# Expert bias matmuls moved from fp32 to a three-part bf16 split, with the bias prefetch deepened by one unit

A Trainium2 kernel in raw Bass, reviewed for correctness before it was run.

## The reference

~~~python
import math
import jax, jax.numpy as jnp
from jax import lax
import numpy as np
D_MODEL = 1024
BATCH = 1
SEQ = 256
DEPTH = 1
DEC_BATCH = 8
DEC_SEQ = 8
PAST_LEN = 2048
PAGE_SIZE = 128
D_MIX = D_MODEL
CONV_W = D_MIX // 2
CONV_GROUPS = 8
CONV_K = 3
LRU_W = D_MIX - CONV_W
LRU_HEADS = 8
LRU_HEAD_DIM = LRU_W // LRU_HEADS
LRU_CONV_K = 4
LRU_C = 8.0
N_EXPERTS = 32
TOP_K = 4
D_FF = D_MODEL
SWIGLU_LIMIT = 7.0
SWIGLU_ALPHA = 1.702
MOE_BLOCK = 128
LN_EPS = 1e-5
RMS_EPS = 1e-6
DEEPNORM_ALPHA = (2.0 * DEPTH) ** 0.25
DEEPNORM_BETA = (8.0 * DEPTH) ** -0.25
IN_COLS = 3 * CONV_W + 2 * LRU_W
kernel_name = "hybrid_conv_rglru_moe_decoder_step"
def _layer_norm(x, g, b):
    xf = x.astype(jnp.float32)
    mu = jnp.mean(xf, axis=-1, keepdims=True)
    var = jnp.mean(jnp.square(xf - mu), axis=-1, keepdims=True)
    y = (xf - mu) * lax.rsqrt(var + LN_EPS) * g.astype(jnp.float32) + b.astype(jnp.float32)
    return y.astype(x.dtype)
def _rms_norm(x, g):
    xf = x.astype(jnp.float32)
    y = xf * lax.rsqrt(jnp.mean(jnp.square(xf), axis=-1, keepdims=True) + RMS_EPS) * g.astype(jnp.float32)
    return y.astype(x.dtype)
def _causal_dwconv(u, buf, w):
    k = w.shape[0]
    s = u.shape[1]
    full = jnp.concatenate([buf.astype(u.dtype), u], axis=1)
    y = full[:, 0:s] * w[0]
    for j in range(1, k):
        y = y + full[:, j:j + s] * w[j]
    return y, full[:, -(k - 1):]
def _lin_comb(left, right):
    a1, b1 = left
    a2, b2 = right
    return a1 * a2, a2 * b1 + b2
def _rg_lru(xr, h0, wa, ba, wi, bi, lam):
    bsz, s, _ = xr.shape
    xh = xr.reshape(bsz, s, LRU_HEADS, LRU_HEAD_DIM)
    r = jax.nn.sigmoid(jnp.einsum('bshi,hij->bshj', xh, wa).reshape(bsz, s, LRU_W) + ba)
    i = jax.nn.sigmoid(jnp.einsum('bshi,hij->bshj', xh, wi).reshape(bsz, s, LRU_W) + bi)
    log_a = (-LRU_C * r.astype(jnp.float32)) * jax.nn.softplus(-lam.astype(jnp.float32))
    a = jnp.exp(log_a)
    mult = jnp.sqrt(-jnp.expm1(2.0 * log_a))
    bvals = (xr * i).astype(jnp.float32) * mult
    a_cum, b_cum = lax.associative_scan(_lin_comb, (a, bvals), axis=1)
    h = a_cum * h0.astype(jnp.float32)[:, None, :] + b_cum
    return h.astype(xr.dtype), h[:, -1].astype(xr.dtype)
def _mixer(x, buf_a, buf_b, h0, w_in, conv_a_w, conv_b_w, conv_b_b,
           lru_wa, lru_ba, lru_wi, lru_bi, lru_lambda, gn_a, gn_b, w_out):
    u = x @ w_in
    xa, gate_b, gate_c, xl, gl = jnp.split(u, [CONV_W, 2 * CONV_W, 3 * CONV_W, 3 * CONV_W + LRU_W], axis=-1)
    ya, new_a = _causal_dwconv(gate_c * xa, buf_a, conv_a_w)
    ya = gate_b * ya
    xc, new_b = _causal_dwconv(xl, buf_b, conv_b_w)
    xc = xc + conv_b_b
    h, h_last = _rg_lru(xc, h0, lru_wa, lru_ba, lru_wi, lru_bi, lru_lambda)
    yb = h * jax.nn.gelu(gl)
    mix = jnp.concatenate([_rms_norm(ya, gn_a), _rms_norm(yb, gn_b)], axis=-1) @ w_out
    return mix, new_a, new_b, h_last
def _moe(x, router_w, router_b, wg, bg, wu, bu, wd, bd):
    shp = x.shape
    xt = x.reshape(-1, D_MODEL)
    t = xt.shape[0]
    logits = (xt @ router_w + router_b).astype(jnp.float32)
    top_v, top_i = lax.top_k(logits, TOP_K)
    gate = jax.nn.softmax(top_v, axis=-1)
    n_assign = t * TOP_K
    flat_e = top_i.reshape(-1)
    flat_tok = jnp.repeat(jnp.arange(t, dtype=jnp.int32), TOP_K)
    flat_w = gate.reshape(-1)
    order = jnp.argsort(flat_e)
    sorted_e = flat_e[order]
    counts = jnp.bincount(flat_e, length=N_EXPERTS)
    padded = (counts + MOE_BLOCK - 1) // MOE_BLOCK * MOE_BLOCK
    start = jnp.cumsum(counts) - counts
    pend = jnp.cumsum(padded)
    pstart = pend - padded
    rank = jnp.arange(n_assign, dtype=jnp.int32) - start[sorted_e]
    dest = pstart[sorted_e] + rank
    n_blocks = -(-n_assign // MOE_BLOCK) + N_EXPERTS
    p = n_blocks * MOE_BLOCK
    tok_buf = jnp.full((p,), t, dtype=jnp.int32).at[dest].set(flat_tok[order])
    w_buf = jnp.zeros((p,), jnp.float32).at[dest].set(flat_w[order])
    block_start = jnp.arange(n_blocks, dtype=jnp.int32) * MOE_BLOCK
    block_expert = jnp.minimum(jnp.searchsorted(pend, block_start, side='right'), N_EXPERTS - 1)
    x_pad = jnp.concatenate([xt, jnp.zeros((1, D_MODEL), xt.dtype)], axis=0)
    xb = x_pad[tok_buf].reshape(n_blocks, MOE_BLOCK, D_MODEL)
    def expert_block(args):
        xblk, e = args
        g = xblk @ wg[e] + bg[e]
        up = xblk @ wu[e] + bu[e]
        g = jnp.minimum(g, SWIGLU_LIMIT)
        up = jnp.clip(up, -SWIGLU_LIMIT, SWIGLU_LIMIT)
        glu = g * jax.nn.sigmoid(SWIGLU_ALPHA * g)
        return ((up + 1.0) * glu) @ wd[e] + bd[e]
    yb = lax.map(expert_block, (xb, block_expert))
    out = jnp.zeros((t + 1, D_MODEL), jnp.float32).at[tok_buf].add(
        yb.reshape(p, D_MODEL).astype(jnp.float32) * w_buf[:, None])
    return out[:t].astype(x.dtype).reshape(shp)
def _layer(x, buf_a, buf_b, h0, w_in, conv_a_w, conv_b_w, conv_b_b, lru_wa, lru_ba, lru_wi, lru_bi,
           lru_lambda, gn_a, gn_b, w_out, ln1_g, ln1_b, router_w, router_b,
           exp_w_gate, exp_b_gate, exp_w_up, exp_b_up, exp_w_down, exp_b_down, ln2_g, ln2_b):
    mix, new_a, new_b, h_last = _mixer(x, buf_a, buf_b, h0, w_in, conv_a_w, conv_b_w, conv_b_b,
                                       lru_wa, lru_ba, lru_wi, lru_bi, lru_lambda, gn_a, gn_b, w_out)
    x = _layer_norm(DEEPNORM_ALPHA * x + mix, ln1_g, ln1_b)
    ff = _moe(x, router_w, router_b, exp_w_gate, exp_b_gate, exp_w_up, exp_b_up, exp_w_down, exp_b_down)
    x = _layer_norm(DEEPNORM_ALPHA * x + ff, ln2_g, ln2_b)
    return x, new_a, new_b, h_last
def setup_inputs(seed: int = 0) -> dict:
    key = jax.random.key(seed)
    ks = jax.random.split(key, 32)
    f32 = jnp.float32
    nrm = lambda k, shp, sc: jax.random.normal(k, shp, f32) * sc
    a0 = jax.random.uniform(ks[12], (DEPTH, LRU_W), f32, 0.9, 0.999)
    return {
        "x_prompt": nrm(ks[0], (BATCH, SEQ, D_MODEL), 1.0),
        "x_sample": nrm(ks[1], (DEC_BATCH, DEC_SEQ, D_MODEL), 1.0),
        "state_conv_a": nrm(ks[2], (DEPTH, DEC_BATCH, CONV_K - 1, CONV_W), 1.0),
        "state_conv_b": nrm(ks[3], (DEPTH, DEC_BATCH, LRU_CONV_K - 1, LRU_W), 1.0),
        "state_lru_h": nrm(ks[4], (DEPTH, DEC_BATCH, LRU_W), 0.5),
        "w_in": nrm(ks[5], (DEPTH, D_MODEL, IN_COLS), D_MODEL ** -0.5),
        "conv_a_w": nrm(ks[6], (DEPTH, CONV_K, CONV_W), CONV_K ** -0.5),
        "conv_b_w": nrm(ks[7], (DEPTH, LRU_CONV_K, LRU_W), LRU_CONV_K ** -0.5),
        "conv_b_b": nrm(ks[8], (DEPTH, LRU_W), 0.02),
        "lru_wa": nrm(ks[9], (DEPTH, LRU_HEADS, LRU_HEAD_DIM, LRU_HEAD_DIM), LRU_HEAD_DIM ** -0.5),
        "lru_ba": nrm(ks[10], (DEPTH, LRU_W), 0.1),
        "lru_wi": nrm(ks[11], (DEPTH, LRU_HEADS, LRU_HEAD_DIM, LRU_HEAD_DIM), LRU_HEAD_DIM ** -0.5),
        "lru_bi": nrm(ks[13], (DEPTH, LRU_W), 0.1),
        "lru_lambda": jnp.log(a0) - jnp.log1p(-a0),
        "gn_a": 1.0 + nrm(ks[14], (DEPTH, CONV_W), 0.02),
        "gn_b": 1.0 + nrm(ks[15], (DEPTH, LRU_W), 0.02),
        "w_out": nrm(ks[16], (DEPTH, D_MIX, D_MODEL), DEEPNORM_BETA * D_MIX ** -0.5),
        "ln1_g": 1.0 + nrm(ks[17], (DEPTH, D_MODEL), 0.02),
        "ln1_b": nrm(ks[18], (DEPTH, D_MODEL), 0.02),
        "router_w": nrm(ks[19], (DEPTH, D_MODEL, N_EXPERTS), D_MODEL ** -0.5),
        "router_b": nrm(ks[20], (DEPTH, N_EXPERTS), 0.01),
        "exp_w_gate": nrm(ks[21], (DEPTH, N_EXPERTS, D_MODEL, D_FF), D_MODEL ** -0.5),
        "exp_b_gate": nrm(ks[22], (DEPTH, N_EXPERTS, D_FF), 0.02),
        "exp_w_up": nrm(ks[23], (DEPTH, N_EXPERTS, D_MODEL, D_FF), D_MODEL ** -0.5),
        "exp_b_up": nrm(ks[24], (DEPTH, N_EXPERTS, D_FF), 0.02),
        "exp_w_down": nrm(ks[25], (DEPTH, N_EXPERTS, D_FF, D_MODEL), DEEPNORM_BETA * D_FF ** -0.5),
        "exp_b_down": nrm(ks[26], (DEPTH, N_EXPERTS, D_MODEL), 0.02),
        "ln2_g": 1.0 + nrm(ks[27], (DEPTH, D_MODEL), 0.02),
        "ln2_b": nrm(ks[28], (DEPTH, D_MODEL), 0.02),
    }
def reference(x_prompt, x_sample, state_conv_a, state_conv_b, state_lru_h,
              w_in, conv_a_w, conv_b_w, conv_b_b, lru_wa, lru_ba, lru_wi, lru_bi, lru_lambda,
              gn_a, gn_b, w_out, ln1_g, ln1_b, router_w, router_b,
              exp_w_gate, exp_b_gate, exp_w_up, exp_b_up, exp_w_down, exp_b_down, ln2_g, ln2_b):
    xp = x_prompt
    xs = x_sample
    pa, pb, ph, sa, sb, sh = [], [], [], [], [], []
    for l in range(DEPTH):
        w = (w_in[l], conv_a_w[l], conv_b_w[l], conv_b_b[l], lru_wa[l], lru_ba[l], lru_wi[l], lru_bi[l],
             lru_lambda[l], gn_a[l], gn_b[l], w_out[l], ln1_g[l], ln1_b[l], router_w[l], router_b[l],
             exp_w_gate[l], exp_b_gate[l], exp_w_up[l], exp_b_up[l], exp_w_down[l], exp_b_down[l],
             ln2_g[l], ln2_b[l])
        zb_a = jnp.zeros((xp.shape[0], CONV_K - 1, CONV_W), xp.dtype)
        zb_b = jnp.zeros((xp.shape[0], LRU_CONV_K - 1, LRU_W), xp.dtype)
        zh = jnp.zeros((xp.shape[0], LRU_W), xp.dtype)
        xp, na, nb, nh = _layer(xp, zb_a, zb_b, zh, *w)
        pa.append(na); pb.append(nb); ph.append(nh)
        xs, na, nb, nh = _layer(xs, state_conv_a[l], state_conv_b[l], state_lru_h[l], *w)
        sa.append(na); sb.append(nb); sh.append(nh)
    prompt_conv_a = jnp.stack(pa)
    prompt_conv_b = jnp.stack(pb)
    prompt_lru_h = jnp.stack(ph)
    sample_conv_a = jnp.stack(sa)
    sample_conv_b = jnp.stack(sb)
    sample_lru_h = jnp.stack(sh)
    return (xp, xs, prompt_conv_a, prompt_conv_b, prompt_lru_h, sample_conv_a, sample_conv_b, sample_lru_h)
_drawn_inputs = setup_inputs
def setup_inputs(seed=0):
    import zlib
    import numpy as np
    out = dict(_drawn_inputs(seed))
    spreads = {}
    factors = {'gn_a': 3.496,
     'gn_b': 3.107,
     'exp_b_gate': 8.0,
     'exp_b_up': 8.0,
     'exp_b_down': 6.406,
     'ln2_g': 9.642,
     'ln2_b': 8.505,
     'router_b': 3.718}
    for name, (base, spread) in spreads.items():
        noise = np.random.default_rng([zlib.crc32(name.encode()), seed]).standard_normal(out[name].shape)
        drawn = base * np.exp(spread * noise) if base else spread * noise
        out[name] = __import__('jax').numpy.asarray(drawn.astype(out[name].dtype))
    for name, factor in factors.items():
        out[name] = (out[name] * factor).astype(out[name].dtype)
    return out
~~~

## The kernel before

This version passed the check below.

Parts that the change does not touch are left out, as marked.

~~~python
import math
from contextlib import ExitStack
import concourse.bass as bass
from concourse import mybir
P = 128
D = 1024
CH = D // P
SEQ = 256
NB, DS = 8, 8
T = SEQ + NB * DS
TILES = [(0, 128), (128, 128), (256, 64)]
CW = 512
CT = CW // P
HIST = 3
SEG = HIST + DS
S0 = HIST + SEQ
FW = S0 + NB * SEG
OW = FW - HIST
NE, TOPK = 32, 4
UT = 64
MAXU = NE + T * TOPK // UT
TABW = MAXU + 1
HALF = D // 2
SLOTW = 4 * D
NSLOT = 6
ALPHA = 2.0 ** 0.25
LIMIT, SWISH = 7.0, 1.702
LN_EPS, RMS_EPS = 1e-5, 1e-6
LRU_C = 8.0
GELU_A, GELU_B = 0.044715, math.sqrt(2.0 / math.pi)
ROW_WA, ROW_WB, ROW_CB, ROW_BA, ROW_BI, ROW_LAM, ROW_GA, ROW_GB = 0, 3, 7, 8, 9, 10, 11, 12
ROW_SA, ROW_SB, ROW_H0, ROWS = 13, 29, 53, 61
OUT_PA, OUT_PB, OUT_PH, OUT_SA, OUT_SB, OUT_SH, OUTS = 0, 2, 5, 6, 22, 46, 54
IN_GROUPS = [(3, 3), (4, 4), (2, 5), (0, 3), (1, 4)]
LRU_BANKS = [(4, 5), (6, 1), (0, 0)]
CONV_BANKS = [(2, 3), (4, 5), (0, 0)]
LOGIT_BANKS = [1, 7, 3]
SUM_BANKS = [(5, 6), (7, 4), (1, 1)]
SUM_ORDER = (0, 2, 1)
PRIOR = [0, 0, 0, 3, 2, 2]
def hybrid_layer(nc, a):
    fp32, bf16 = mybir.dt.float32, mybir.dt.bfloat16
    i32, u32 = mybir.dt.int32, mybir.dt.uint32
    ALU, ACT, AX = mybir.AluOpType, mybir.ActivationFunctionType, mybir.AxisListType
    with ExitStack() as ctx:
        def sb(name, shape, dt=fp32):
            return ctx.enter_context(nc.sbuf_tensor(name, shape, dt))
        def sem(name):
            return ctx.enter_context(nc.semaphore(name))
        ring = sb("ring", [P, NSLOT, SLOTW])
        x = sb("x", [P, 3, D])
        xT = sb("xT", [P, CH, T])
        ident = sb("ident", [P, P])
        ones = sb("ones", [P, P])
        ones_bf = sb("ones_bf", [P, P], bf16)
        earlier_bf = sb("earlier_bf", [P, P], bf16)
        four_ident = sb("four_ident", [P, NE])
        half_sel = sb("half_sel", [2, P])
        iota_i = sb("iota_i", [P, P], i32)
        iota_e = sb("iota_e", [P, NE])
        unit_base = sb("unit_base", [P, TABW])
        unit_steps = sb("unit_steps", [P, T // UT - 1])
        iota_s = sb("iota_s", [P, UT])
        part_1 = sb("part_1", [P, 1])
        router_w = sb("router_w", [P, CH, NE])
        router_b = sb("router_b", [P, NE])
        ln_g = sb("ln_g", [P, D])
        ln_b = sb("ln_b", [P, D])
        stats = sb("stats", [P, 3, 12])
        mean_var = sb("mean_var", [P, 3, 2])
        rstd = sb("rstd", [P, 3])
        shift = sb("shift", [P, 3])
        unit_expert = sb("unit_expert", [1, TABW], i32)
        units_through = sb("units_through", [1, NE], i32)
        last_unit = sb("last_unit", [1, 1], i32)
        AREA = 15600
        area = sb("area", [P, AREA])
        at = [0]
        def carve(parts, *dims, dt=fp32):
            n = math.prod(dims)
            v = area[0:parts, at[0]:at[0] + n]
            at[0] += n
            assert at[0] <= AREA, at[0]
            if dt != fp32:
                v = v.bitcast(dt)
            if len(dims) == 2:
                v = v.rearrange("p (a b) -> p a b", b=dims[1])
            elif len(dims) == 3:
                v = v.rearrange("p (a b c) -> p a b c", b=dims[1], c=dims[2])
            return v
        xl_pad = carve(P, CT, FW)
        cv_pad = carve(P, CT, FW)
        xc = carve(P, CT, OW)
        decay = carve(P, CT, OW)
        drive = carve(P, CT, OW)
        mult = carve(P, CT, OW)
        gate_c = carve(P, CT, T)
# ... lines 98 to 106 left out
        wa_bd = carve(P, CT, P)
        wi_bd = carve(P, CT, P)
        rms = carve(P, 6)
        states = carve(P, CT, 64)
        states_out = carve(OUTS, CW)
        mixer_end = at[0]
        mixT = sb("mixT", [P, CH, T])
        at[0] = 0
        total = carve(P, 3, D)
        logit_part = carve(P, 3, P)
        logits = carve(P, 3, NE)
        top_v = carve(P, 3, 8)
        top_i = carve(P, 3, 8)
        top_f = carve(P, 3, TOPK)
        gates = carve(P, 3, TOPK)
        gsum = carve(P, 6)
        onehot = carve(P, 3, TOPK * NE)
        chosen_f = carve(P, 3, NE)
        more = carve(P, NE, T // UT - 1)
        n_more = carve(P, NE)
        ends = carve(P, NE + 1)
        pos = carve(P, 3, NE)
        place = carve(P, 3, NE)
        gate_of = carve(P, 3, NE)
        member = carve(P, 3, UT)
        gated = carve(P, 3, P)
        spread = carve(P, T)
        picked = carve(P, 3, TOPK * NE)
        ended = carve(P, NE)
        expert_col = carve(P, 1)
        x_rows = carve(P, HALF)
        xTu = carve(P, HALF)
        hTu = carve(P, HALF)
        g_min = carve(P, HALF)
        up_clip = carve(P, HALF)
        sig = carve(P, HALF)
        hid = carve(P, HALF)
        y_rows = carve(P, HALF)
        bias_rows = carve(2, 3, HALF)
        chosen = sb("chosen", [P, 3, NE], bf16)
        bank = [ctx.enter_context(nc.psum_tensor(f"bank{i}", [P, 512], fp32)) for i in range(8)]
        S = {n: sem(n) for n in (
            "first_cols params_in gatew_in router_in ln1_in ln2_in "
            "ident_ok four_ok consts_ok pads_ok bd_zero hist_ok "
            "xt_psum xt_dve xt_act chan_psum chan_ok lam_abs lam_exp lam_w lam_ln lam_ok "
            "proj_done xl_ok gl_ok c_ok bank_dve plain_ok xc_ok gates_psum sig_ok gelu_in gelu_t ath_ok one_m mult_ok "
            "x_scaled h_ok sqb_ok rmsb_psum rmsb_in rmsb_ok yb_ok conv_ok gained_ok sqa_ok rmsa_psum rmsa_in rmsa_ok "
            "cv_ok states_ok states_psum states_sb states_dma "
            "lru_psum lru_left out_psum resid_ok centred_ok var_ok rstd_ok shift_ok norm_ok scaled_ok "
            "x1t_psum x1t_act part_psum part_ok logit_psum top_ok exp_ok chosen_ok zero_ok rank_psum "
            "expert_col_ok expert_psum tab_ok gu_bias_in gu_bias_used down_bias_in down_bias_used "
            "gate_done gate_free up_done up_free sig_done glu_ok hid_ok "
            "member_ok gathered rows_ok xu_psum xu_ok hu_psum hu_ok y_done y_ok "
            "gated_ok spread_psum spread_ok combined total_ok "
            "ln2_centred ln2_var ln2_rstd ln2_norm out_dma dve_step act_step pool_step").split()}
        slot_loaded = [sem(f"slot_loaded{i}") for i in range(NSLOT)]
        x_in, x1_ok, ln2_ok = ([sem(f"{n}{t}") for t in range(3)] for n in ("x_in", "x1_ok", "ln2_ok"))
        half_used = [sem(f"half_used{m}") for m in range(3)]
        product_done = ["gate_done", "up_done", "y_done"]
        block = ctx.enter_context(nc.Block())
        w_in_v = a["w_in"][0].rearrange("(c p) n -> p c n", p=P)
        w_out_v = a["w_out"][0].rearrange("(c p) n -> p c n", p=P)
        experts = [a["exp_w_gate"][0], a["exp_w_up"][0], a["exp_w_down"][0]]
        biases = [a["exp_b_gate"][0], a["exp_b_up"][0], a["exp_b_down"][0]]
        def slot_src(s, e):
            m = experts[s // 2]
            rows = m[e, (s % 2) * HALF:(s % 2 + 1) * HALF, :] if isinstance(e, int) else \
                m[bass.ds(e, 1), (s % 2) * HALF:(s % 2 + 1) * HALF, :].rearrange("o k n -> (o k) n")
            return rows.rearrange("(c p) n -> p c n", p=P)
        def slot(s):
            return ring[:, s, :].rearrange("p (c n) -> p c n", n=D)
        def sample_cols(v_, j):
            w_ = v_[:, j, S0:OW]
            return bass.AP(tensor=w_.tensor, offset=w_.offset, ap=[w_.ap[0], (SEG, NB), (1, DS)])
        @block.sync
        def _(sp):
            for t, (t0, n) in enumerate(TILES):
                src = a["x_prompt"][0, t0:t0 + n, :] if t < 2 else a["x_sample"].rearrange("b s d -> (b s) d")
                sp.dma_start(x[0:n, t, :], src).then_inc(x_in[t], 16)
            for i, (g, s) in enumerate(IN_GROUPS[:3]):
                first_col = g * CW
                if i == 0:
                    first_col += 2 * P
                    sp.dma_start(ring[:, s, :].rearrange("p (c n) -> p c n", n=CW)[:, :, 0:2 * P],
                                 w_in_v[:, :, g * CW:first_col]).then_inc(S["first_cols"], 16)
                if i == 1:
                    sp.wait_ge(S["params_in"], 16 * 11)
                sp.dma_start(ring[:, s, :].rearrange("p (c n) -> p c n", n=CW)[:, :, first_col - g * CW:CW],
                             w_in_v[:, :, first_col:(g + 1) * CW]).then_inc(slot_loaded[s], 16)
            for s in range(3):
# ... lines 197 to 204 left out
            sp.dma_start(slot(3), w_out_v[:, 0:CT, :]).then_inc(slot_loaded[3], 16)
            for s, done, count in ((4, "proj_done", 5 * CT), (5, "lru_psum", 3), (3, "out_psum", 3)):
                sp.wait_ge(S[done], count)
                sp.dma_start(slot(s), slot_src(s, 0)).then_inc(slot_loaded[s], 16)
            for t in range(3):
                sp.wait_ge(x1_ok[t], 1)
            for v, name in ((ln_g, "ln2_g"), (ln_b, "ln2_b")):
                sp.dma_start(v[:, :], a[name].partition_broadcast(P).rearrange("p o n -> p (o n)"))\
                    .then_inc(S["ln2_in"], 16)
            sp.wait_ge(S["tab_ok"], 1)
            def expert_load(e, before):
                used = sp.value_load(units_through[0:1, before], min_val=1, max_val=MAXU)
                for s in range(NSLOT):
                    sp.wait_ge(half_used[s // 2] if s % 2 == 0 else S[product_done[s // 2]], used)
                    sp.dma_start(slot(s), slot_src(s, e)).then_inc(slot_loaded[s], 16)
            expert_load(1, slice(0, 1))
            with sp.Fori(2, NE) as e:
                expert_load(e, bass.ds(e - 1, 1))
            for t in (1, 0, 2):
                t0, n = TILES[t]
                sp.wait_ge(ln2_ok[t], 1)
                dst = a["y_prompt"][0, t0:t0 + n, :] if t < 2 else a["y_sample"].rearrange("b s d -> (b s) d")
                sp.dma_start(dst, total[0:n, t, :]).then_inc(S["out_dma"], 16)
            sp.wait_ge(S["out_dma"], 48)
            sp.wait_ge(S["states_dma"], 96)
        @block.gpsimd
        def _(pool):
            g = nc.gpsimd
            step = [0]
            def settle(ins):
                step[0] += 1
                ins.then_inc(S["pool_step"], 1)
                pool.wait_ge(S["pool_step"], step[0])
            settle(g.memset(ident[:, :], 0.0))
            g.affine_select(out=ident[:, :], in_=ident[:, :], compare_op=ALU.not_equal, fill=1.0, base=0,
                            pattern=[[-1, P]], channel_multiplier=1).then_inc(S["ident_ok"], 1)
            g.memset(ones[:, :], 1.0).then_inc(S["consts_ok"], 1)
            settle(g.memset(ones_bf[:, :], 1.0))
            g.affine_select(out=earlier_bf[:, :], in_=ones_bf[:, :], compare_op=ALU.is_gt, fill=0.0, base=0,
                            pattern=[[1, P]], channel_multiplier=-1).then_inc(S["consts_ok"], 1)
            pool.wait_ge(S["consts_ok"], 2)
            settle(g.affine_select(out=half_sel[:, :], in_=ones[0:2, :], compare_op=ALU.is_ge, fill=0.0,
                                   base=0, pattern=[[1, P]], channel_multiplier=-UT))
            g.affine_select(out=half_sel[:, :], in_=half_sel[:, :], compare_op=ALU.is_ge, fill=0.0,
                            base=UT - 1, pattern=[[-1, P]], channel_multiplier=UT).then_inc(S["consts_ok"], 1)
            settle(g.iota(iota_i[:, :], pattern=[[1, P]], base=0, channel_multiplier=0))
            g.tensor_copy(iota_e[:, :], iota_i[:, 0:NE]).then_inc(S["consts_ok"], 1)
            g.tensor_copy(iota_s[:, :], iota_i[:, 0:UT]).then_inc(S["consts_ok"], 1)
            g.tensor_scalar(unit_steps[:, :], iota_i[:, 1:T // UT], UT, None, ALU.mult).then_inc(S["consts_ok"], 1)
            pool.wait_ge(S["consts_ok"], 6)
            settle(g.iota(iota_i[:, 0:TABW], pattern=[[UT, TABW]], base=1, channel_multiplier=0))
            settle(g.tensor_copy(unit_base[:, :], iota_i[:, 0:TABW]))
            settle(g.iota(iota_i[:, 0:1], pattern=[[1, 1]], base=1, channel_multiplier=1))
            g.tensor_copy(part_1[:, :], iota_i[:, 0:1]).then_inc(S["consts_ok"], 1)
            pool.wait_ge(S["chan_ok"], 1)
            samples = slice(S0, FW)
            for j in range(CT):
                last = g.tensor_copy(
                    xl_pad[:, j, samples].rearrange("p (b s) -> p b s", s=SEG)[:, :, 0:3],
                    chan[:, j, ROW_SB:ROW_SB + 3 * NB].rearrange("p (b k) -> p b k", k=3))
                last = g.tensor_copy(
                    cv_pad[:, j, samples].rearrange("p (b s) -> p b s", s=SEG)[:, :, 1:3],
                    chan[:, j, ROW_SA:ROW_SA + 2 * NB].rearrange("p (b k) -> p b k", k=2))
                last.then_inc(S["hist_ok"], 1)
            def put(col, n, src):
                return g.tensor_copy(states[:, :, col:col + n], src)
            def put_samples(j, col, n, src, first_col):
                return g.tensor_copy(
                    states[:, j, col:col + n * NB].rearrange("p (b k) -> p b k", k=n),
                    src.rearrange("p (b s) -> p b s", s=SEG)[:, :, first_col:first_col + n])
            pool.wait_ge(S["xl_ok"], CT)
            put(OUT_PB, 3, xl_pad[:, :, S0 - 3:S0])
            for j in range(CT):
                put_samples(j, OUT_SB, 3, xl_pad[:, j, samples], SEG - 3)
            pool.wait_ge(S["h_ok"], 1)
            put(OUT_PH, 1, xc[:, :, SEQ - 1:SEQ])
            for j in range(CT):
                g.tensor_copy(states[:, j, OUT_SH:OUT_SH + NB], xc[:, j, S0 + DS - 1:OW:SEG])
            pool.wait_ge(S["cv_ok"], 4 * 2)
            put(OUT_PA, 2, cv_pad[:, :, S0 - 2:S0])
            for j in range(CT):
                last = put_samples(j, OUT_SA, 2, cv_pad[:, j, samples], SEG - 2)
            last.then_inc(S["states_ok"], 1)
            pool.wait_ge(S["ln1_in"], 32)
            pool.wait_ge(S["norm_ok"], 1)
            settle(g.tensor_tensor(x[:, 0, :], x[:, 0, :], ln_g[:, :], ALU.mult))
            g.tensor_tensor(x[:, 0, :], x[:, 0, :], ln_b[:, :], ALU.add).then_inc(x1_ok[0], 1)
            def bias_load(e, m, s):
                src = biases[m][e, :].rearrange("(h n) -> h n", h=2) if isinstance(e, int) else \
                    biases[m][bass.ds(e, 1), :].rearrange("o (h n) -> (o h) n", h=2)
                pool.dma_start(bias_rows[:, m, :], src).then_inc(S[s], 16)
            pool.wait_ge(S["states_dma"], 96)
            bias_load(0, 0, "gu_bias_in")
            bias_load(0, 1, "gu_bias_in")
            bias_load(0, 2, "down_bias_in")
            pool.wait_ge(S["tab_ok"], 1)
            n_unit = pool.value_load(units_through[0:1, NE - 1:NE], min_val=NE, max_val=MAXU)
            with pool.Fori(0, n_unit) as u:
                e = pool.value_load(unit_expert[0:1, bass.ds(u + 1, 1)], min_val=0, max_val=NE - 1)
                pool.wait_ge(S["tab_ok"], 1)
                pool.wait_ge(S["gu_bias_used"], u + 1)
                bias_load(e, 0, "gu_bias_in")
                bias_load(e, 1, "gu_bias_in")
                pool.wait_ge(S["tab_ok"], 1)
                pool.wait_ge(S["down_bias_used"], u + 1)
                bias_load(e, 2, "down_bias_in")
            pool.wait_ge(S["gu_bias_in"], n_unit * 32 + 32)
            pool.wait_ge(S["down_bias_in"], n_unit * 16 + 16)
            pool.wait_ge(S["ln2_in"], 32)
            pool.wait_ge(S["ln2_norm"], 1)
            settle(g.tensor_tensor(total[:, 0, :], total[:, 0, :], ln_g[:, :], ALU.mult))
            g.tensor_tensor(total[:, 0, :], total[:, 0, :], ln_b[:, :], ALU.add).then_inc(ln2_ok[0], 1)
        @block.scalar
        def _(act):
            s_ = nc.scalar
            step = [0]
            def settle(ins):
                step[0] += 1
                ins.then_inc(S["act_step"], 1)
                act.wait_ge(S["act_step"], step[0])
            for row, name, n in ((ROW_WA, "conv_a_w", 3), (ROW_WB, "conv_b_w", 4)):
                act.dma_start(params[row:row + n, :], a[name][0]).then_inc(S["params_in"], 16)
            for row, name in ((ROW_CB, "conv_b_b"), (ROW_BA, "lru_ba"), (ROW_BI, "lru_bi"), (ROW_LAM, "lru_lambda"),
                              (ROW_GA, "gn_a"), (ROW_GB, "gn_b")):
                act.dma_start(params[row:row + 1, :], a[name]).then_inc(S["params_in"], 16)
            act.dma_start(params[ROW_SA:ROW_SB, :], a["state_conv_a"][0].rearrange("b k c -> (b k) c"))\
                .then_inc(S["params_in"], 16)
            act.dma_start(params[ROW_SB:ROW_H0, :], a["state_conv_b"][0].rearrange("b k c -> (b k) c"))\
                .then_inc(S["params_in"], 16)
            act.dma_start(params[ROW_H0:ROWS, :], a["state_lru_h"][0]).then_inc(S["params_in"], 16)
            act.wait_ge(S["bd_zero"], 1)
            for dst, name in ((wa_bd, "lru_wa"), (wi_bd, "lru_wi")):
                for odd in range(2):
                    act.dma_start(dst[64 * odd:64 * odd + 64, :, 64 * odd:64 * odd + 64],
                                  a[name][0].rearrange("(j two) i o -> two i j o", two=2)[odd])\
                        .then_inc(S["gatew_in"], 16)
            act.dma_start(router_w[:, :, :], a["router_w"][0].rearrange("(c p) e -> p c e", p=P))\
                .then_inc(S["router_in"], 16)
            act.dma_start(router_b[:, :], a["router_b"].partition_broadcast(P).rearrange("p o n -> p (o n)"))\
                .then_inc(S["router_in"], 16)
            for v, name in ((ln_g, "ln1_g"), (ln_b, "ln1_b")):
                act.dma_start(v[:, :], a[name].partition_broadcast(P).rearrange("p o n -> p (o n)"))\
                    .then_inc(S["ln1_in"], 16)
            act.wait_ge(S["lam_abs"], 1)
            s_.activation(small[:, 1, :], small[:, 0, :], ACT.Exp, scale=-1.0).then_inc(S["lam_exp"], 1)
            act.wait_ge(S["lam_w"], 1)
# ... lines 351 to 445 left out
            s_.copy(xTu, bank[3][:, :]).then_inc(S["xu_ok"], 1)
            act.wait_ge(S["tab_ok"], 1)
            n_unit = act.value_load(units_through[0:1, NE - 1:NE], min_val=NE, max_val=MAXU)
            with act.Fori(0, n_unit) as u:
                act.wait_ge(S["gate_free"], u + 2)
                s_.activation(sig, g_min, ACT.Sigmoid, scale=SWISH).then_inc(S["sig_done"], 1)
# ... lines 452 to 469 left out
        def _(dve):
# ... lines 471 to 608 left out
            def add_product(t, banks, col, s):
                n = TILES[t][1]
                for h_ in range(2):
                    src = banks[h_][0:n, :] if t < 2 else banks[h_][UT * h_:UT * h_ + UT, :]
                    last = v.scalar_tensor_tensor(x[0:n, t, h_ * 512:(h_ + 1) * 512], src, rms[0:n, col + t:col + t + 1],
                                                  x[0:n, t, h_ * 512:(h_ + 1) * 512], ALU.mult, ALU.add)
                last.then_inc(S[s], 1)
# ... lines 616 to 623 left out
            dve.wait_ge(S["rmsa_ok"], 1)
            def moments(src, t, n, s):
                v.bn_stats(stats[0:n, t, 0:6], src[0:n, t, 0:512])
                settle(v.bn_stats(stats[0:n, t, 6:12], src[0:n, t, 512:1024]))
                settle(v.bn_aggr(mean_var[0:n, t, :], stats[0:n, t, :].rearrange("p (a b) -> p a b", b=6)))
                settle(v.tensor_scalar(rstd[0:n, t:t + 1], mean_var[0:n, t, 1:2], LN_EPS, None, ALU.add))
                v.reciprocal(rstd[0:n, t:t + 1], rstd[0:n, t:t + 1]).then_inc(S[s], 1)
            def offset(t):
                v.scalar_tensor_tensor(shift[:, t:t + 1], mean_var[:, t, 0:1], -1.0, rstd[:, t:t + 1],
                                       ALU.mult, ALU.mult).then_inc(S["shift_ok"], 1)
            def affine(dst, t, n, centred, count, root, s):
                v.scalar_tensor_tensor(dst[0:n, t, :], dst[0:n, t, :], mean_var[0:n, t, 0:1], ln_g[0:n, :],
                                       ALU.subtract, ALU.mult).then_inc(S[centred], 1)
                dve.wait_ge(S[centred], count)
                dve.wait_ge(S[root], t + 1)
                v.scalar_tensor_tensor(dst[0:n, t, :], dst[0:n, t, :], rstd[0:n, t:t + 1], ln_b[0:n, :],
# ... lines 640 to 717 left out
            dve.wait_ge(S["expert_psum"], 1)
            v.tensor_scalar(unit_expert[:, :], bank[7][0:1, 0:TABW], float(NE - 1), None, ALU.min)\
                .then_inc(S["tab_ok"], 1)
            dve.wait_ge(S["tab_ok"], 1)
            dve.wait_ge(S["scaled_ok"], 3)
            dve.sem_inc(S["gate_free"], 1)
            n_last = dve.value_load(last_unit[0:1, 0:1], min_val=NE - 1, max_val=MAXU - 1)
            def add_results(u):
                for i, t in enumerate(SUM_ORDER):
                    n = TILES[t][1]
                    dve.wait_ge(S["combined"], u * 3 + (i + 1))
                    for h_ in range(2):
                        b = bank[SUM_BANKS[t][h_]]
                        src = b[0:n, :] if t < 2 else b[UT * h_:UT * h_ + UT, :]
                        cols = slice(h_ * HALF, (h_ + 1) * HALF)
                        last = v.tensor_tensor(total[0:n, t, cols], src, total[0:n, t, cols], ALU.add)
                    last.then_inc(S["total_ok"], 1)
            def unit(u, next_expert, next_unit):
# ... lines 736 to 748 left out
                gated_members(next_expert)
            second = dve.value_load(unit_expert[0:1, 1:2], min_val=0, max_val=NE - 1)
            unit(0, bass.ds(second, 1), slice(1, 2))
            with dve.Fori(0, n_last) as before:
                e = dve.value_load(unit_expert[0:1, bass.ds(before + 2, 1)], min_val=0, max_val=NE - 1)
                add_results(before)
                unit(before + 1, bass.ds(e, 1), bass.ds(before + 2, 1))
            add_results(n_last)
            dve.wait_ge(S["ln2_in"], 32)
# ... lines 758 to 767 left out
        def _(pe):
            mm = nc.tensor.matmul
            pe.wait_ge(S["ident_ok"], 1)
            for t, (t0, n) in enumerate(TILES):
# ... lines 772 to 784 left out
            def gate_products(j):
                pe.wait_ge(S["xc_ok"], j + 1)
                if j:
                    pe.wait_ge(S["sig_ok"], j)
                mm(bank[4][:, 0:OW], wa_bd[:, j, :], xc[:, j, :], start=True, stop=True)
                mm(bank[5][:, 0:OW], wi_bd[:, j, :], xc[:, j, :], start=True, stop=True)\
                    .then_inc(S["gates_psum"], 1)
            def sum_squares(col, ok, s):
                pe.wait_ge(S[ok], 1)
                for t, (t0, n) in enumerate(TILES):
                    for j in range(CT):
                        last = mm(bank[7][0:n, col + t:col + t + 1], tmp[:, j, t0:t0 + n], ones[:, 0:1],
                                  start=j == 0, stop=j == CT - 1)
                last.then_inc(S[s], 1)
            freed = {1: ("xl_ok", 1), 2: ("gl_ok", 1), 3: ("c_ok", 1), 4: ("cv_ok", 2)}
            seen = [0] * NSLOT
            for gi, (g, s) in enumerate(IN_GROUPS):
                seen[s] += 1
                w = ring[:, s, :].rearrange("p (c n) -> p c n", n=CW)
                for j in range(CT):
# ... lines 805 to 811 left out
                    for c in range(CH):
                        last = mm(bank[j][:, 0:T], w[:, c, j * P:(j + 1) * P], xT[:, c, :],
                                  start=c == 0, stop=c == CH - 1)
                    last.then_inc(S["proj_done"], 1)
# ... lines 816 to 824 left out
            def out_product(t, banks, grp, s):
# ... lines 826 to 828 left out
                for h_, c in sides:
                    out = bank[banks[h_]][0:n, :] if t < 2 else bank[banks[h_]][UT * h_:UT * h_ + UT, :]
                    last = mm(out, mixT[:, grp * CT + c, t0:t0 + n], slot(s)[:, c, h_ * 512:(h_ + 1) * 512],
                              start=c == 0, stop=c == CT - 1, skip_group_check=t == 2)
                return last
            pe.wait_ge(S["yb_ok"], 1)
            pe.wait_ge(slot_loaded[5], 32)
# ... lines 836 to 865 left out
            def router(t):
                t0, n = TILES[t]
                pe.wait_ge(S["x1t_act"], t + 1)
                for c in range(CH):
                    j = c % 4
                    last = mm(bank[LOGIT_BANKS[t]][j * NE:(j + 1) * NE, 0:n], router_w[:, c, :], xT[:, c, t0:t0 + n],
                              start=c < 4, stop=c >= 4, tile_position=(0, j * NE), skip_group_check=True)
                last.then_inc(S["part_psum"], 1)
            def logit_sum(t):
                n = TILES[t][1]
                pe.wait_ge(S["part_ok"], t + 1)
                mm(bank[LOGIT_BANKS[t]][0:n, 0:NE], logit_part[:, t, 0:n], four_ident[:, :], start=True, stop=True)\
                    .then_inc(S["logit_psum"], 1)
            x1t(0)
# ... lines 880 to 889 left out
            for t, (t0, n) in enumerate(TILES):
                for t2 in range(t):
                    mm(bank[6][:, t * NE:(t + 1) * NE], ones_bf[:, :], chosen[:, t2, :],
                       start=t2 == 0, stop=False)
                mm(bank[6][:, t * NE:(t + 1) * NE], earlier_bf[0:n, :], chosen[0:n, t, :],
                   start=t == 0, stop=True)
            for t, (t0, n) in enumerate(TILES):
                last = mm(bank[6][:, 3 * NE:4 * NE], ones_bf[0:n, :], chosen[0:n, t, :],
                          start=t == 0, stop=t == 2)
            last.then_inc(S["rank_psum"], 1)
            def gather():
                for t, (t0, n) in enumerate(TILES):
                    for side in range(2):
                        last = mm(bank[3][side * UT:(side + 1) * UT, :], member[0:n, t, :],
                                  x[0:n, t, side * HALF:(side + 1) * HALF], start=t == 0, stop=t == 2,
                                  skip_group_check=True)
                last.then_inc(S["gathered"], 1)
            def transposed(b, src, s):
                for c in range(4):
                    last = nc.tensor.transpose(bank[b][:, c * P:(c + 1) * P], src[:, c * P:(c + 1) * P], ident[:, :])
                last.then_inc(S[s], 1)
            pe.wait_ge(S["member_ok"], 1)
            gather()
            pe.wait_ge(S["expert_col_ok"], 1)
            mm(bank[7][0:1, 0:TABW], expert_col[0:TABW, :], ident[0:TABW, 0:TABW], start=True, stop=True)\
                .then_inc(S["expert_psum"], 1)
            pe.wait_ge(S["rows_ok"], 1)
            transposed(3, x_rows, "xu_psum")
            pe.wait_ge(S["tab_ok"], 1)
            n_last = pe.value_load(last_unit[0:1, 0:1], min_val=NE - 1, max_val=MAXU - 1)
            def product(b, m, left, s, e, between=None):
                for hf in range(2):
                    pe.wait_ge(slot_loaded[2 * m + hf], e * 16 + 16 * (PRIOR[2 * m + hf] + 1))
                    w = slot(2 * m + hf)
                    for c in range(4):
                        lhsT = left[:, c * P + hf * UT:c * P + hf * UT + UT]
                        end = hf == 1 and c == 3
                        for side in range(2):
                            last = mm(bank[b][side * UT:(side + 1) * UT, :], lhsT,
                                      w[:, c, side * HALF:(side + 1) * HALF], start=False, stop=end,
                                      skip_group_check=True)
                    if hf == 0:
                        last.then_inc(half_used[m], 1)
                        if between:
                            between()
                last.then_inc(S[s], 1)
            def biased(b, m):
                return mm(bank[b][:, :], half_sel[:, :], bias_rows[:, m, :], start=True, stop=False,
                          skip_group_check=True)
            def combine(u):
                pe.wait_ge(S["spread_ok"], u + 1)
                pe.wait_ge(S["y_ok"], u + 1)
                for t in SUM_ORDER:
                    t0, n = TILES[t]
                    for h_ in range(2):
                        b = bank[SUM_BANKS[t][h_]]
                        last = mm(b[0:n, :] if t < 2 else b[UT * h_:UT * h_ + UT, :],
                                  spread[UT * h_:UT * h_ + UT, t0:t0 + n], y_rows[UT * h_:UT * h_ + UT, :],
                                  start=True, stop=True, skip_group_check=True)
                    last.then_inc(S["combined"], 1)
            def unit(u, e, before=None):
                pe.wait_ge(S["xu_ok"], u + 1)
                pe.wait_ge(S["gu_bias_in"], u * 32 + 32)
                pe.wait_ge(S["gate_free"], u + 1)
                biased(0, 0)
                product(0, 0, xTu, "gate_done", e, between=None if before is None else lambda: combine(before))
                if before is not None:
                    pe.wait_ge(S["total_ok"], before * 3 + 2)
                biased(1, 1).then_inc(S["gu_bias_used"], 1)
                product(1, 1, xTu, "up_done", e)
                if before is not None:
                    pe.wait_ge(S["total_ok"], before * 3 + 3)
                pe.wait_ge(S["gated_ok"], u + 1)
                for t, (t0, n) in enumerate(TILES):
                    last = nc.tensor.transpose(bank[5][:, t0:t0 + n], gated[0:n, t, :], ident[0:n, 0:n])
                last.then_inc(S["spread_psum"], 1)
                pe.wait_ge(S["member_ok"], u + 2)
                gather()
                pe.wait_ge(S["down_bias_in"], u * 16 + 16)
                biased(2, 2).then_inc(S["down_bias_used"], 1)
                pe.wait_ge(S["hid_ok"], u + 1)
                transposed(4, hid, "hu_psum")
                pe.wait_ge(S["rows_ok"], u + 2)
                transposed(3, x_rows, "xu_psum")
                pe.wait_ge(S["hu_ok"], u + 1)
                product(2, 2, hTu, "y_done", e)
            unit(0, 0)
            with pe.Fori(0, n_last) as before:
                e = pe.value_load(unit_expert[0:1, bass.ds(before + 1, 1)], min_val=0, max_val=NE - 1)
                unit(before + 1, e, before)
            combine(n_last)
_INS = ["x_prompt", "x_sample", "state_conv_a", "state_conv_b", "state_lru_h", "w_in", "conv_a_w", "conv_b_w",
        "conv_b_b", "lru_wa", "lru_ba", "lru_wi", "lru_bi", "lru_lambda", "gn_a", "gn_b", "w_out", "ln1_g", "ln1_b",
        "router_w", "router_b", "exp_w_gate", "exp_b_gate", "exp_w_up", "exp_b_up", "exp_w_down", "exp_b_down",
        "ln2_g", "ln2_b"]
_OUTS = [("y_prompt", (1, SEQ, D)), ("y_sample", (NB, DS, D)), ("prompt_conv_a", (1, 1, 2, CW)),
         ("prompt_conv_b", (1, 1, 3, CW)), ("prompt_lru_h", (1, 1, CW)), ("sample_conv_a", (1, NB, 2, CW)),
         ("sample_conv_b", (1, NB, 3, CW)), ("sample_lru_h", (1, NB, CW))]
def kernel(**inputs):
    import numpy as np
    import concourse.bacc as bacc
    from concourse.bass_utils import run_bass_kernel_spmd
    nc = bacc.Bacc("TRN2", target_bir_lowering=False, num_devices=1)
    arrays, args = {}, {}
    for name in _INS:
        v = np.ascontiguousarray(inputs[name])
        arrays[f"in_{name}"] = v
        args[name] = nc.dram_tensor(f"in_{name}", v.shape, mybir.dt.from_np(v.dtype), kind="ExternalInput").ap()
    for name, shape in _OUTS:
        args[name] = nc.dram_tensor(f"out_{name}", shape, mybir.dt.float32, kind="ExternalOutput").ap()
    hybrid_layer(nc, args)
    r = run_bass_kernel_spmd(nc, [arrays], core_ids=[0])
    return tuple(r.results[0][f"out_{name}"] for name, _ in _OUTS)
~~~

## The change

The matmul that seeds each expert product with its bias should run in bf16 instead of fp32 without losing precision. GpSimd splits each fp32 bias into a high, a middle and a low bf16 part on partitions 0, 32 and 64. One 66-row bf16 matmul against a matching selector adds the three parts back together in PSUM. The raw bias DMA runs one unit further ahead, so the split overlaps the products; the unit table gains one entry for this.

~~~diff
--- before.py
+++ after.py
@@ -18,9 +18,9 @@
 OW = FW - HIST
 NE, TOPK = 32, 4
 UT = 64
 MAXU = NE + T * TOPK // UT
-TABW = MAXU + 1
+TABW = MAXU + 2
 HALF = D // 2
 SLOTW = 4 * D
 NSLOT = 6
 ALPHA = 2.0 ** 0.25
@@ -55,8 +55,10 @@
         ones_bf = sb("ones_bf", [P, P], bf16)
         earlier_bf = sb("earlier_bf", [P, P], bf16)
         four_ident = sb("four_ident", [P, NE])
         half_sel = sb("half_sel", [2, P])
+        part_sel = sb("part_sel", [66, P], bf16)
+        bias_parts = sb("bias_parts", [66, 3, HALF], bf16)
         iota_i = sb("iota_i", [P, P], i32)
         iota_e = sb("iota_e", [P, NE])
         unit_base = sb("unit_base", [P, TABW])
         unit_steps = sb("unit_steps", [P, T // UT - 1])
@@ -141,9 +143,9 @@
         up_clip = carve(P, HALF)
         sig = carve(P, HALF)
         hid = carve(P, HALF)
         y_rows = carve(P, HALF)
-        bias_rows = carve(2, 3, HALF)
+        bias_rows = carve(34, 3, HALF)
         chosen = sb("chosen", [P, 3, NE], bf16)
         bank = [ctx.enter_context(nc.psum_tensor(f"bank{i}", [P, 512], fp32)) for i in range(8)]
         S = {n: sem(n) for n in (
             "first_cols params_in gatew_in router_in ln1_in ln2_in "
@@ -154,8 +156,9 @@
             "cv_ok states_ok states_psum states_sb states_dma "
             "lru_psum lru_left out_psum resid_ok centred_ok var_ok rstd_ok shift_ok norm_ok scaled_ok "
             "x1t_psum x1t_act part_psum part_ok logit_psum top_ok exp_ok chosen_ok zero_ok rank_psum "
             "expert_col_ok expert_psum tab_ok gu_bias_in gu_bias_used down_bias_in down_bias_used "
+            "parts_zero sel_ok high_ok rest_ok mid_ok gu_split down_split "
             "gate_done gate_free up_done up_free sig_done glu_ok hid_ok "
             "member_ok gathered rows_ok xu_psum xu_ok hu_psum hu_ok y_done y_ok "
             "gated_ok spread_psum spread_ok combined total_ok "
             "ln2_centred ln2_var ln2_rstd ln2_norm out_dma dve_step act_step pool_step").split()}
@@ -250,9 +253,14 @@
             settle(g.iota(iota_i[:, :], pattern=[[1, P]], base=0, channel_multiplier=0))
             g.tensor_copy(iota_e[:, :], iota_i[:, 0:NE]).then_inc(S["consts_ok"], 1)
             g.tensor_copy(iota_s[:, :], iota_i[:, 0:UT]).then_inc(S["consts_ok"], 1)
             g.tensor_scalar(unit_steps[:, :], iota_i[:, 1:T // UT], UT, None, ALU.mult).then_inc(S["consts_ok"], 1)
+            g.memset(bias_parts[:, :, :], 0.0).then_inc(S["parts_zero"], 1)
+            g.memset(part_sel[:, :], 0.0).then_inc(S["parts_zero"], 1)
+            pool.wait_ge(S["parts_zero"], 2)
             pool.wait_ge(S["consts_ok"], 6)
+            for p in (0, 32, 64):
+                g.tensor_copy(part_sel[p:p + 2, :], half_sel[:, :]).then_inc(S["sel_ok"], 1)
             settle(g.iota(iota_i[:, 0:TABW], pattern=[[UT, TABW]], base=1, channel_multiplier=0))
             settle(g.tensor_copy(unit_base[:, :], iota_i[:, 0:TABW]))
             settle(g.iota(iota_i[:, 0:1], pattern=[[1, 1]], base=1, channel_multiplier=1))
             g.tensor_copy(part_1[:, :], iota_i[:, 0:1]).then_inc(S["consts_ok"], 1)
@@ -291,26 +299,56 @@
             g.tensor_tensor(x[:, 0, :], x[:, 0, :], ln_b[:, :], ALU.add).then_inc(x1_ok[0], 1)
             def bias_load(e, m, s):
                 src = biases[m][e, :].rearrange("(h n) -> h n", h=2) if isinstance(e, int) else \
                     biases[m][bass.ds(e, 1), :].rearrange("o (h n) -> (o h) n", h=2)
-                pool.dma_start(bias_rows[:, m, :], src).then_inc(S[s], 16)
+                pool.dma_start(bias_rows[0:2, m, :], src).then_inc(S[s], 16)
             pool.wait_ge(S["states_dma"], 96)
-            bias_load(0, 0, "gu_bias_in")
-            bias_load(0, 1, "gu_bias_in")
+            def load_gu(e):
+                bias_load(e, 0, "gu_bias_in")
+                bias_load(e, 1, "gu_bias_in")
+            def split(m0, m1, count, s):
+                parts, whole, rest = bias_parts[:, m0:m1, :], bias_rows[0:2, m0:m1, :], bias_rows[32:34, m0:m1, :]
+                g.tensor_copy(parts[0:2], whole).then_inc(S["high_ok"], 1)
+                pool.wait_ge(S["parts_zero"], 2)
+                pool.wait_ge(S["high_ok"], count)
+                g.tensor_tensor(rest, whole, parts[0:2], ALU.subtract).then_inc(S["rest_ok"], 1)
+                pool.wait_ge(S["parts_zero"], 2)
+                pool.wait_ge(S["rest_ok"], count)
+                g.tensor_copy(parts[32:34], rest).then_inc(S["mid_ok"], 1)
+                pool.wait_ge(S["parts_zero"], 2)
+                pool.wait_ge(S["mid_ok"], count)
+                g.tensor_tensor(parts[64:66], rest, parts[32:34], ALU.subtract).then_inc(S[s], 1)
+            load_gu(0)
             bias_load(0, 2, "down_bias_in")
+            pool.wait_ge(S["gu_bias_in"], 32)
+            split(0, 2, 1, "gu_split")
+            pool.wait_ge(S["down_bias_in"], 16)
+            split(2, 3, 2, "down_split")
             pool.wait_ge(S["tab_ok"], 1)
             n_unit = pool.value_load(units_through[0:1, NE - 1:NE], min_val=NE, max_val=MAXU)
+            e = pool.value_load(unit_expert[0:1, 1:2], min_val=0, max_val=NE - 1)
+            pool.wait_ge(S["gu_split"], 1)
+            load_gu(e)
+            pool.wait_ge(S["down_split"], 1)
+            bias_load(e, 2, "down_bias_in")
             with pool.Fori(0, n_unit) as u:
-                e = pool.value_load(unit_expert[0:1, bass.ds(u + 1, 1)], min_val=0, max_val=NE - 1)
+                e = pool.value_load(unit_expert[0:1, bass.ds(u + 2, 1)], min_val=0, max_val=NE - 1)
                 pool.wait_ge(S["tab_ok"], 1)
+                pool.wait_ge(S["gu_bias_in"], u * 32 + 64)
                 pool.wait_ge(S["gu_bias_used"], u + 1)
-                bias_load(e, 0, "gu_bias_in")
-                bias_load(e, 1, "gu_bias_in")
+                split(0, 2, u * 2 + 3, "gu_split")
                 pool.wait_ge(S["tab_ok"], 1)
+                pool.wait_ge(S["gu_split"], u + 2)
+                load_gu(e)
+                pool.wait_ge(S["tab_ok"], 1)
+                pool.wait_ge(S["down_bias_in"], u * 16 + 32)
                 pool.wait_ge(S["down_bias_used"], u + 1)
+                split(2, 3, u * 2 + 4, "down_split")
+                pool.wait_ge(S["tab_ok"], 1)
+                pool.wait_ge(S["down_split"], u + 2)
                 bias_load(e, 2, "down_bias_in")
-            pool.wait_ge(S["gu_bias_in"], n_unit * 32 + 32)
-            pool.wait_ge(S["down_bias_in"], n_unit * 16 + 16)
+            pool.wait_ge(S["gu_bias_in"], n_unit * 32 + 64)
+            pool.wait_ge(S["down_bias_in"], n_unit * 16 + 32)
             pool.wait_ge(S["ln2_in"], 32)
             pool.wait_ge(S["ln2_norm"], 1)
             settle(g.tensor_tensor(total[:, 0, :], total[:, 0, :], ln_g[:, :], ALU.mult))
             g.tensor_tensor(total[:, 0, :], total[:, 0, :], ln_b[:, :], ALU.add).then_inc(ln2_ok[0], 1)
@@ -933,9 +971,9 @@
                         if between:
                             between()
                 last.then_inc(S[s], 1)
             def biased(b, m):
-                return mm(bank[b][:, :], half_sel[:, :], bias_rows[:, m, :], start=True, stop=False,
+                return mm(bank[b][:, :], part_sel[:, :], bias_parts[:, m, :], start=True, stop=False,
                           skip_group_check=True)
             def combine(u):
                 pe.wait_ge(S["spread_ok"], u + 1)
                 pe.wait_ge(S["y_ok"], u + 1)
@@ -948,9 +986,9 @@
                                   start=True, stop=True, skip_group_check=True)
                     last.then_inc(S["combined"], 1)
             def unit(u, e, before=None):
                 pe.wait_ge(S["xu_ok"], u + 1)
-                pe.wait_ge(S["gu_bias_in"], u * 32 + 32)
+                pe.wait_ge(S["gu_split"], u + 1)
                 pe.wait_ge(S["gate_free"], u + 1)
                 biased(0, 0)
                 product(0, 0, xTu, "gate_done", e, between=None if before is None else lambda: combine(before))
                 if before is not None:
@@ -964,16 +1002,17 @@
                     last = nc.tensor.transpose(bank[5][:, t0:t0 + n], gated[0:n, t, :], ident[0:n, 0:n])
                 last.then_inc(S["spread_psum"], 1)
                 pe.wait_ge(S["member_ok"], u + 2)
                 gather()
-                pe.wait_ge(S["down_bias_in"], u * 16 + 16)
+                pe.wait_ge(S["down_split"], u + 1)
                 biased(2, 2).then_inc(S["down_bias_used"], 1)
                 pe.wait_ge(S["hid_ok"], u + 1)
                 transposed(4, hid, "hu_psum")
                 pe.wait_ge(S["rows_ok"], u + 2)
                 transposed(3, x_rows, "xu_psum")
                 pe.wait_ge(S["hu_ok"], u + 1)
                 product(2, 2, hTu, "y_done", e)
+            pe.wait_ge(S["sel_ok"], 3)
             unit(0, 0)
             with pe.Fori(0, n_last) as before:
                 e = pe.value_load(unit_expert[0:1, bass.ds(before + 1, 1)], min_val=0, max_val=NE - 1)
                 unit(before + 1, e, before)
~~~

## The check

The check is the build for the chip, then a run in the instruction-level simulator with its race detector on. The run must end, and the outputs must be finite and agree with the reference within bounds. The ways it can end:

A. it passes
B. a data race: two accesses to the same memory (SBUF, PSUM or DRAM) that nothing orders, a PSUM bank conflict among them
C. a semaphore race: a wait that different increments can meet, or an increment or clear that is not ordered with a wait and can change what the wait sees
D. deadlock or hang: instructions wait on each other for ever, whether the build finds the cycle, the simulator stops, or the run times out
E. NaN or inf turns up in an output or on the way
F. wrong values: finite, but they differ from the reference by more than the check allows
G. a read of memory that was never written or still holds another tile's data, or an access out of bounds
H. the build refuses the kernel: no space, an operand or instruction that the hardware rules do not allow, or a check of the builder such as low-precision accumulation
I. the chip stops the program with an error

## The review, before the run

**Counts, gate/up.** `gu_bias_in` is 32 after `load_gu(0)` and 64 after the load before the loop. Each trip adds 32, so trip u's wait for `u * 32 + 64` equals everything issued so far. `gu_split` is 1 before the loop and u+2 after trip u, while PE unit u waits for u+1. Pool waits for `gu_bias_used` up to n_unit, and PE runs units 0 to n_last, which is n_unit units. The tail wait `n_unit * 32 + 64` is exact.

**Counts, down and shared.** `down_bias_in` goes 16, 32, then 16 per trip; the loop waits for `u * 16 + 32` and the tail for `n_unit * 16 + 32`. `high_ok`, `rest_ok` and `mid_ok` each stand at 2 before the loop. The two splits of trip u bring them to 2u+3 and 2u+4, as passed in. Only Pool increments them.

**Cycle.** PE unit u+1 needs Pool's gate/up split of trip u. That needs `gu_bias_used` from unit u and `down_bias_used` from unit u-1. PE's down product of unit u needs only trip u-1. Nothing waits on its own future.

**`bias_rows[0:2]`.** The DMA writes it, and the high copy and first subtract read it. The reload follows `gu_split` or `down_split`, whose increment sits behind waits on `high_ok` and `rest_ok`. Both reads are over by then.

**`bias_rows[32:34]`.** The last subtract reads it. Pool waits for that subtract's `gu_split` or `down_split` before the next split writes those columns.

**`bias_parts`.** PE reads all 66 rows. Both memsets are closed by `parts_zero` at 2. The three part writes reach PE through `high_ok`, `mid_ok` and the final split semaphore. Overwriting waits for `gu_bias_used` or `down_bias_used`. The gate/up increment sits on `biased(1, 1)`, after `biased(0, 0)` on the in-order PE. The Trainium skill's GPSIMD Engine Reference warns that consecutive Pool instructions do not synchronise the Q7 cores; here every dependent step, including 0 to 32 and 32 to 64, has a semaphore wait.

**`part_sel`.** The memset is awaited, `half_sel` is covered by `consts_ok` at 6, and PE waits for `sel_ok` at 3 before unit 0. No selector or bias row is left unwritten, so no NaN enters through 66 contraction rows.

**Area overlay.** `bias_rows` keeps columns 10000 to 11536 of `area` and gains partitions up to 33. The earlier mixer users span these partitions as they span 0 and 1. The same `norm_ok` and `states_dma` waits precede the new writes, and 96 covers all six state DMAs.

**Table.** MAXU is 52 and TABW is 54. Pool's largest index is 51+2 = 53, in bounds. Entries past the last unit are clamped by `float(NE - 1)`, so the spare prefetch reads a valid expert. `expert_col[0:TABW]` stays within 128 partitions.

**Space.** The SBUF allocations total about 210,200 bytes per partition against roughly 212,992 usable. The new tensors cost 3,328. Alignment leaves a small margin. Named semaphores rise from about 128 to 135.

**Operand rules.** Each `tensor_tensor` takes both inputs from one start partition, 0 for the first and 32 for the second; only the output moves. All starts are 0, 32 or 64. The matmul has bf16 on both sides and writes a full fp32 bank with `start=True`; the fp32 products accumulate onto it as before. bf16 matmuls already exist in the rank counts.

**Numerics.** The subtract order is whole minus high, then rest minus middle. Three bf16 parts hold about 24 bits, and the selector is exactly 0 or 1. The half layout matches `half_sel`.

**Least trust.** The GpSimd instructions in `split` deserve it: mixed fp32 and bf16 inputs, and outputs on other partitions than the inputs. No line shown used that on Pool before. The overlay behind omitted lines comes second.

A 86%, B 4%, C 2%, D 2%, E 1%, F 1%, G 1%, H 3%, I 0%.

Forecast: A

## The result

The version failed with a data race.

~~~text
RaceCondition: Serialization hazard (Pool instruction with Q7 core 0 writing SBUF partitions 32-47 then Pool instruction with Q7 core 2 writing SBUF partitions 32-47): the earlier instruction is Pool instruction #20 and engine Pool is only synchronized with Pool instructions through #18 when the current instruction issues; two Q7 cores both reading, or both writing, the same 16 SBUF partitions at the same time can corrupt data and hang the Pool engine (seen on trn2 hardware). Make the Pool engine wait for the earlier instruction's completion before it issues the current one.
Earlier instruction:
I-179 :  PL TensorCopy out=[dt.bfloat16@part_sel_set+4096:[[128, 2], [1, 128]]] in=[dt.float32@half_sel_set:[[128, 2], [1, 128]]]  update:S[sel_ok]++1
Current instruction:
I-181 :  PL Iota out=[dt.int32@iota_i_set:[[128, 128], [1, 54]]] pattern=[[64, 54]] base=1 channel_multiplier=0  update:S[pool_step]++1
~~~

## The repair

A later version passed the same check. Against the failing version:

~~~diff
--- before.py
+++ after.py
@@ -252,20 +252,21 @@
                             base=UT - 1, pattern=[[-1, P]], channel_multiplier=UT).then_inc(S["consts_ok"], 1)
             settle(g.iota(iota_i[:, :], pattern=[[1, P]], base=0, channel_multiplier=0))
             g.tensor_copy(iota_e[:, :], iota_i[:, 0:NE]).then_inc(S["consts_ok"], 1)
             g.tensor_copy(iota_s[:, :], iota_i[:, 0:UT]).then_inc(S["consts_ok"], 1)
             g.tensor_scalar(unit_steps[:, :], iota_i[:, 1:T // UT], UT, None, ALU.mult).then_inc(S["consts_ok"], 1)
             g.memset(bias_parts[:, :, :], 0.0).then_inc(S["parts_zero"], 1)
             g.memset(part_sel[:, :], 0.0).then_inc(S["parts_zero"], 1)
             pool.wait_ge(S["parts_zero"], 2)
             pool.wait_ge(S["consts_ok"], 6)
-            for p in (0, 32, 64):
+            for i, p in enumerate((0, 32, 64)):
                 g.tensor_copy(part_sel[p:p + 2, :], half_sel[:, :]).then_inc(S["sel_ok"], 1)
+                pool.wait_ge(S["sel_ok"], i + 1)
             settle(g.iota(iota_i[:, 0:TABW], pattern=[[UT, TABW]], base=1, channel_multiplier=0))
             settle(g.tensor_copy(unit_base[:, :], iota_i[:, 0:TABW]))
             settle(g.iota(iota_i[:, 0:1], pattern=[[1, 1]], base=1, channel_multiplier=1))
             g.tensor_copy(part_1[:, :], iota_i[:, 0:1]).then_inc(S["consts_ok"], 1)
             pool.wait_ge(S["chan_ok"], 1)
             samples = slice(S0, FW)
             for j in range(CT):
                 last = g.tensor_copy(
                     xl_pad[:, j, samples].rearrange("p (b s) -> p b s", s=SEG)[:, :, 0:3],
@@ -315,42 +316,46 @@
                 pool.wait_ge(S["rest_ok"], count)
                 g.tensor_copy(parts[32:34], rest).then_inc(S["mid_ok"], 1)
                 pool.wait_ge(S["parts_zero"], 2)
                 pool.wait_ge(S["mid_ok"], count)
                 g.tensor_tensor(parts[64:66], rest, parts[32:34], ALU.subtract).then_inc(S[s], 1)
             load_gu(0)
             bias_load(0, 2, "down_bias_in")
             pool.wait_ge(S["gu_bias_in"], 32)
             split(0, 2, 1, "gu_split")
+            pool.wait_ge(S["gu_split"], 1)
             pool.wait_ge(S["down_bias_in"], 16)
             split(2, 3, 2, "down_split")
             pool.wait_ge(S["tab_ok"], 1)
             n_unit = pool.value_load(units_through[0:1, NE - 1:NE], min_val=NE, max_val=MAXU)
             e = pool.value_load(unit_expert[0:1, 1:2], min_val=0, max_val=NE - 1)
             pool.wait_ge(S["gu_split"], 1)
             load_gu(e)
             pool.wait_ge(S["down_split"], 1)
             bias_load(e, 2, "down_bias_in")
             with pool.Fori(0, n_unit) as u:
                 e = pool.value_load(unit_expert[0:1, bass.ds(u + 2, 1)], min_val=0, max_val=NE - 1)
+                used, next_split = pool.to_reg(u + 1), pool.to_reg(u + 2)
+                gu_in, down_in = pool.to_reg(u * 32 + 64), pool.to_reg(u * 16 + 32)
+                gu_count, down_count = pool.to_reg(u * 2 + 3), pool.to_reg(u * 2 + 4)
                 pool.wait_ge(S["tab_ok"], 1)
-                pool.wait_ge(S["gu_bias_in"], u * 32 + 64)
-                pool.wait_ge(S["gu_bias_used"], u + 1)
-                split(0, 2, u * 2 + 3, "gu_split")
+                pool.wait_ge(S["gu_bias_in"], gu_in)
+                pool.wait_ge(S["gu_bias_used"], used)
+                split(0, 2, gu_count, "gu_split")
                 pool.wait_ge(S["tab_ok"], 1)
-                pool.wait_ge(S["gu_split"], u + 2)
+                pool.wait_ge(S["gu_split"], next_split)
                 load_gu(e)
                 pool.wait_ge(S["tab_ok"], 1)
-                pool.wait_ge(S["down_bias_in"], u * 16 + 32)
-                pool.wait_ge(S["down_bias_used"], u + 1)
-                split(2, 3, u * 2 + 4, "down_split")
+                pool.wait_ge(S["down_bias_in"], down_in)
+                pool.wait_ge(S["down_bias_used"], used)
+                split(2, 3, down_count, "down_split")
                 pool.wait_ge(S["tab_ok"], 1)
-                pool.wait_ge(S["down_split"], u + 2)
+                pool.wait_ge(S["down_split"], next_split)
                 bias_load(e, 2, "down_bias_in")
             pool.wait_ge(S["gu_bias_in"], n_unit * 32 + 64)
             pool.wait_ge(S["down_bias_in"], n_unit * 16 + 32)
             pool.wait_ge(S["ln2_in"], 32)
             pool.wait_ge(S["ln2_norm"], 1)
             settle(g.tensor_tensor(total[:, 0, :], total[:, 0, :], ln_g[:, :], ALU.mult))
             g.tensor_tensor(total[:, 0, :], total[:, 0, :], ln_b[:, :], ALU.add).then_inc(ln2_ok[0], 1)
         @block.scalar
         def _(act):
~~~

## Which parts matter

Each of these was run through the same check:

- only the part of the repair at lines 261 to 263 (from `for p in (0, 32, 64):`) of the failing version: passed the check
- only the part of the repair at lines 324 to 324 (from `pool.wait_ge(S["down_bias_in"], 16)`) of the failing version: failed with a data race, as before
- only the part of the repair at lines 335 to 347 (from `pool.wait_ge(S["tab_ok"], 1)`) of the failing version: failed with a data race, as before

## Why

The fault is in GpSimd's start-up code:

`for p in (0, 32, 64):`
`g.tensor_copy(part_sel[p:p + 2, :], half_sel[:, :]).then_inc(S["sel_ok"], 1)`
`settle(g.iota(iota_i[:, 0:TABW], pattern=[[UT, TABW]], base=1, channel_multiplier=0))`

All three copies read `half_sel` on partitions 0 and 1 and write partitions p and p+1. In the message, I-179 writes `part_sel_set+4096`. With a row of 128 elements that is partition 32, so I-179 is the p = 32 copy. The message says Q7 core 0 does this write, into partitions 32-47. So the core that owns the input partitions writes into a block that ordinarily belongs to core 2.

The next different kind of Pool instruction is the `iota`, I-181, which writes 54 columns of `iota_i` on all 128 partitions. Core 2 writes its share on partitions 32-47. The bytes differ, since `part_sel` and `iota_i` are separate tensors. The checker objects because two Q7 cores write the same 16-partition block with no ordering between them.

Nothing on Pool orders the two instructions. `sel_ok` is incremented by the copies, but only PE waits for it, before `unit(0, 0)`. The waits before the loop, `parts_zero` at 2 and `consts_ok` at 6, cover earlier instructions only. `settle` waits after the `iota`, not before it.

The tool's numbers agree. Pool is synchronised through #18 and the earlier instruction is #20. If #20 is the p = 32 copy, #19 is the p = 0 copy, and neither copy has been waited for.

The p = 0 copy is harmless under this rule, because core 0 writes its own block both times. By the same arithmetic the p = 64 copy would clash with core 4 on partitions 64-79. The tool stopped at one pair and does not report that one.

The repair that removes the fault is the added `pool.wait_ge(S["sel_ok"], i + 1)` in this loop, with `enumerate` only supplying the count. Pool now waits for each copy to complete before issuing the next instruction, so core 0 has finished on partitions 32-47 and 64-79 before the `iota` is issued. This is a real ordering and does not merely hide the report. PE's `pe.wait_ge(S["sel_ok"], 3)` is unaffected. This part alone passed the check.

The other two parts have nothing to do with this failure. The added `pool.wait_ge(S["gu_split"], 1)` between the first two splits, run alone, still failed with the race. So did the `to_reg` lines, which keep every wait value the same and only hold it in registers. Since the first part passed without them, `split` as first written, in and before the loop, satisfies the check.

The evidence does not settle whether one `pool.wait_ge(S["sel_ok"], 3)` after the loop would be enough (not run). Nor does it show what purpose the other two parts serve.

## On a chip

It could fail there. The tool's message says that two Q7 cores writing the same 16 partitions at once can corrupt data and hang the Pool engine, as seen on trn2 hardware, and the Trainium skill's "GPSIMD Engine Reference" says one core may start the next instruction while another is still writing. How often these small copies would really overlap the `iota` on a chip is not shown.

## The review in hindsight

The step that stopped short, though true as written, is "The memset is awaited, `half_sel` is covered by `consts_ok` at 6, and PE waits for `sel_ok` at 3 before unit 0." It followed `part_sel` only to PE, which reads it. It assumed that Pool itself needs no wait when its next instruction touches other bytes.

The same assumption lies in "here every dependent step, including 0 to 32 and 32 to 64, has a semaphore wait". That considered only steps that read an earlier step's data. It cited the warning that Q7 cores are not synchronised, yet applied it only to those steps.

The review came close. It distrusted "outputs on other partitions than the inputs" on Pool, but placed that in `split` and did not work out which Q7 core writes which block. The p = 32 and p = 64 `part_sel` copies have the same property, and Pool has no wait on their `sel_ok`.

The code showed the arrangement before any run: inputs on partitions 0-1, outputs on 32-33 and 64-65, then a 128-partition `iota`, with no Pool wait on `sel_ok` between them. The exact rule, that two Q7 cores must not both read, or both write, the same 16 partitions at the same time, comes from the tool's message; the pair it names writes different tensors.

## What to carry to other kernels

When a change adds a GpSimd instruction whose output starts in a different 16-partition block from its input, work out which Q7 core writes which block. Then look at the Pool instructions before and after it. If two cores both read, or both write, the same block, Pool must wait for the earlier instruction's completion before it issues the later one, even when the bytes differ; a read and a write of the same bytes by different cores need a wait as well. A wait on another engine for the same semaphore does not by itself order two Pool instructions.
